# A change to a kernel

A Trainium2 kernel in raw Bass. Each change is traced through the code before it is run; then its result is given, and at the end why.

## The inputs

From the reference program:

~~~python
D_MODEL = 1024
BATCH = 1
SEQ = 256
DEPTH = 1
D_MIX = D_MODEL
CONV_WIDTH = D_MIX // 2
CONV_GROUPS = 8
CONV_K = 3
GLA_WIDTH = D_MIX - CONV_WIDTH
GLA_HEADS = 4
GLA_DV = GLA_WIDTH // GLA_HEADS
GLA_DK = GLA_DV // 2
GLA_RANK = 16
GLA_NORMALIZER = 16.0
GLA_CHUNK = 64
N_EXPERTS = 32
TOP_K = 4
D_FF = D_MODEL
SWIGLU_LIMIT = 7.0
SWIGLU_ALPHA = 1.702
MOE_BLOCK = 256
RMS_EPS = 1e-5
D_IN = 3 * CONV_WIDTH + 2 * GLA_HEADS * GLA_DK + 2 * GLA_WIDTH + GLA_RANK
kernel_name = "hybrid_conv_gla_moe_block"
_drawn_inputs = setup_inputs
def setup_inputs(seed: int = 0) -> dict:
    key = jax.random.key(seed)
    ks = jax.random.split(key, 17)
    f32 = jnp.float32
    def nrm(k, shape, scale):
        return jax.random.normal(k, shape, f32) * scale
    return {
        "x": nrm(ks[0], (BATCH, SEQ, D_MODEL), 1.0),
        "norm_mix_g": 1.0 + nrm(ks[1], (DEPTH, D_MODEL), 0.02),
        "w_in": nrm(ks[2], (DEPTH, D_MODEL, D_IN), D_MODEL ** -0.5),
        "conv_w": nrm(ks[3], (DEPTH, CONV_K, CONV_WIDTH), CONV_K ** -0.5),
        "w_gk_up": nrm(ks[4], (DEPTH, GLA_RANK, GLA_HEADS * GLA_DK), GLA_RANK ** -0.5),
        "b_gk_up": nrm(ks[5], (DEPTH, GLA_HEADS * GLA_DK), 0.1),
        "gla_norm_g": 1.0 + nrm(ks[6], (DEPTH, GLA_DV), 0.02),
        "w_out": nrm(ks[7], (DEPTH, D_MIX, D_MODEL), D_MIX ** -0.5),
        "norm_ffn_g": 1.0 + nrm(ks[8], (DEPTH, D_MODEL), 0.02),
        "w_router": nrm(ks[9], (DEPTH, D_MODEL, N_EXPERTS), D_MODEL ** -0.5),
        "b_router": nrm(ks[10], (DEPTH, N_EXPERTS), 0.01),
        "w_gate_up": nrm(ks[11], (DEPTH, N_EXPERTS, D_MODEL, 2 * D_FF), D_MODEL ** -0.5),
        "b_gate_up": nrm(ks[12], (DEPTH, N_EXPERTS, 2 * D_FF), 0.02),
        "w_down": nrm(ks[13], (DEPTH, N_EXPERTS, D_FF, D_MODEL), D_FF ** -0.5),
        "b_down": nrm(ks[14], (DEPTH, N_EXPERTS, D_MODEL), 0.02),
        "norm_final_g": 1.0 + nrm(ks[15], (D_MODEL,), 0.02),
    }
def setup_inputs(seed=0):
    import zlib
    import numpy as np
    out = dict(_drawn_inputs(seed))
    spreads = {}
    factors = {'gla_norm_g': 3.248,
     'b_router': 2.917,
     'b_gate_up': 6.225,
     'b_down': 7.204,
     'norm_final_g': 2.868}
    for name, (base, spread) in spreads.items():
        noise = np.random.default_rng([zlib.crc32(name.encode()), seed]).standard_normal(out[name].shape)
        drawn = base * np.exp(spread * noise) if base else spread * noise
        out[name] = jnp.asarray(drawn.astype(out[name].dtype))
    for name, factor in factors.items():
        out[name] = (out[name] * factor).astype(out[name].dtype)
    return out
~~~

## The kernel

This version passes the check below. Parts that the changes do not touch are left out, as marked.

~~~python
import numpy as np
import concourse.bass as bass
from concourse import mybir
from contextlib import ExitStack
P = 128
D = 1024
T = 256
TT = T // P
KT = D // P
CONV = 512
CT = CONV // P
TAPS = 3
HEADS = 4
DK = 64
DV = 128
PAIRS = HEADS // 2
CH = 64
NCH = T // CH
RANK = 16
QUAD = 32
# ... lines 21 to 28 left out
BLOCKS = T // SLOTS
EXTRA = T * TOP // SLOTS
# ... lines 31 to 33 left out
COL_BGK, COL_GLA, COL_CONV, COL_FFN = 0, 2, 3, 3 + TAPS * CT
# ... lines 35 to 108 left out
def build(nc, x, x_cols, cols_in, w_qk, w_in, w_gk_down, w_gk_up, w_out, w_router, b_router, w_expert, b_gate_up, w_down_last, b_down, norm_final_g, out):
# ... lines 110 to 119 left out
    with ctx:
        def sem(name):
            return ctx.enter_context(nc.semaphore(name))
# ... lines 123 to 138 left out
        y_t = at("y_t", [P, KT, T], 8192)
# ... lines 140 to 145 left out
        (p_t, bdn, gates_t, bias_t, ident, ones, before, slot1, gates, rank1, chosen, table,
         cols, ss, ss3, rest, root, var, lnv, rstd, tmp2, eps_c, one_c, n_items, cnt, more, block_c, boff_c, exp_c, place, extra1,
         hot, n_f, lmax, four, ngt, ssh, minus_half) = row((
             ("p_t", [P, T], f32), ("bdn", [P, HALF], f32), ("gates_t", [P, TT, P], f32),
             ("bias_t", [P, 2, F // P, E], f32), ("ident", [P, P], f32),
             ("ones", [P, P], f32), ("before", [P, P], f32), ("slot1", [P, P], f32), ("gates", [P, TT, E], f32),
# ... lines 152 to 154 left out
             ("eps_c", [P, 1], f32), ("one_c", [P, 1], f32), ("n_items", [1, 2], i32), ("cnt", [E, 1], f32),
# ... lines 156 to 166 left out
        gk, la, lb, e_neg, e_rem, k_rem, reset, wgk, gkl = row((
            ("gk", [P, PAIRS, T], f32), ("la", [P, PAIRS, T], f32), ("lb", [P, PAIRS, T], f32),
            ("e_neg", [P, PAIRS, T], f32), ("e_rem", [P, PAIRS, T], f32), ("k_rem", [P, PAIRS, T], f32),
            ("reset", [P, PAIRS * NCH, CH], f32), ("wgk", [P, KT, QUAD], f32), ("gkl", [P, T], f32)),
            slot_at(6), slot_end(6))
        qk, k_dec, q_dec, e_pos, k_row, wgu = row((
            ("qk", [P, 2, PAIRS, T], f32), ("k_dec", [P, PAIRS, 2, T], f32), ("q_dec", [P, PAIRS, T], f32),
            ("e_pos", [P, PAIRS, T], f32), ("k_row", [P, TT, PAIRS * P], f32), ("wgu", [P, PAIRS, P], f32)),
            slot_at(7), slot_end(7))
        h_sums = at("h_sums", [P, 4, 4, P], slot_at(6))
        parts_of = at("parts_of", [P, PARTS, 2, P], slot_at(6) + 8192)
        w_sum = at("w_sum", [P, 4, 2 * P], slot_at(6) + 12288)
        v_row, state, sc = row((
            ("v_row", [P, TT, HEADS * DV], f32), ("state", [P, NCH - 1, PAIRS, 2, DV], f32),
            ("sc", [P, TT, HEADS, P], f32)), slot_at(8), slot_end(8))
        g_t, sil, conv, u_t = row((
            ("g_t", [P, HEADS, T], f32), ("sil", [P, HEADS, T], f32), ("conv", [P, CT, T], f32),
# ... lines 184 to 189 stand in the diff
            ("g_h", [P, GPAD + KT * T], f32), ("u_pad", [P, CT, T + TAPS - 1], f32), ("wr", [P, KT, E], f32),
            ("wr_g", [P, KT, E], f32), ("bc", [P, T], f32), ("parts_sb", [P, P], f32),
            ("ident4", [P, E], f32)), slot_at(10), slot_end(10))
        y_sums = at("y_sums", [P, 2, 4, P], slot_at(10) + 4 * (GPAD + KT * T))
        g_mix = g_h[:, 0:KT]
        h_t = g_h[:, GPAD:GPAD + KT * T].rearrange("p (k t) -> p k t", k=KT)
        y_out = at("y_out", [P, TT, D], slot_at(SPARE[0]))
        g_bc = at("g_bc", [P, D], slot_at(SPARE[0]) + 8192)
        slot1x = at("slot1x", [P, BLOCKS, P], slot_at(SPARE[0]) + 12288)
        act_last = at("act_last", [P, F // P, SLOTS], slot_at(SPARE[0]) + 14336)
        x_t_last = at("x_t_last", [P, KT, SLOTS], slot_at(SPARE[1]))
        p_t_last = at("p_t_last", [P, T], slot_at(SPARE[1]) + 2048)
        def act_of(it):
            return act_last if isinstance(it, int) and it == E - 1 else act
        def x_t_of(it):
# ... lines 205 to 207 left out
        bank = [ctx.enter_context(nc.psum_tensor(f"bank{i}", [P, 512], f32)) for i in range(4)]
# ... lines 209 to 231 left out
        s_ol = sem("o_log_ready")
# ... lines 233 to 248 left out
        s_part = sem("block_product_kept")
        s_quad = sem("quadrant_ready")
        s_gk = sem("gk_ready")
        s_gkb = sem("gk_biased")
        s_ln = sem("softplus_ready")
        s_cs = sem("log_sums_ready")
        s_ex = sem("decays_ready")
        s_dec = sem("decayed_ready")
        s_kt = sem("k_transposed")
        s_krow = sem("k_row_ready")
        s_kv = sem("kv_ready")
        s_st = sem("state_ready")
        s_sc = sem("scores_ready")
        s_sck = sem("scores_kept")
        s_mask = sem("scores_masked")
        s_o = sem("o_ready")
# ... lines 265 to 270 stand in the diff
        s_ys = sem("y_sum_ready")
        s_wsum = sem("out_weight_sum_ready")
        s_xo = sem("out_product_added")
        s_op = sem("out_projected")
        s_x2 = sem("x2_ready")
        s_parts = sem("partial_logits_ready")
        s_partk = sem("partial_logits_kept")
        s_id4 = sem("stacked_identity_ready")
        s_lg = sem("logits_ready")
        s_lgk = sem("logits_less_max")
        s_le = sem("logits_exp")
        s_cho = sem("chosen_ready")
        s_rk = sem("ranked")
        s_cnt = sem("counted")
        s_more = sem("more_ready")
# ... lines 286 to 316 left out
        s_zl = sem("last_z_half_ready")
        s_yl = sem("last_half_added")
        s_gb = sem("g_final_broadcast")
        s_gbk = sem("g_final_ready")
        s_xg2 = sem("x3_times_g")
        s_sq = sem("x3_squared")
        s_xgx = sem("x3_times_g_again")
        s_sqx = sem("x3_squared_again")
        s_tot = sem("x3_mean_square_ready")
        s_pow = sem("x3_rstd_ready")
        s_fin = sem("out_ready_dve")
        s_fin1 = sem("out_ready_act")
        s_slot1x = sem("slot_table_ready")
        s_out = sem("out_stored")
        s_dve = sem("dve_step")
# ... lines 332 to 337 stand in the diff
        def chunk_view(c, k):
            return ring[mix_slot(c)][:, :].rearrange("p (k n) -> p k n", k=k)
        def w_block(c, m, half):
            return chunk_view(BLOCKED[c], KT)[:, 4 * half:4 * half + 4, 2 * P * m:2 * P * (m + 1)]
        def h_block(half, t):
            return h_t[:, 4 * half:4 * half + 4, t * P:(t + 1) * P]
        def out_block(m, half):
            k = slice(0, CT) if half else slice(CT, KT)
            return ring[mix_slot(WO)][:, :].rearrange("p (q k c) -> p q k c", q=2, k=KT)[:, m, k, :]
        def y_block(half, t):
            k = slice(0, CT) if half else slice(CT, KT)
            return y_t[:, k, t * P:(t + 1) * P]
        def quad_of(x, m, t):
            return x[:, 2 * m:2 * m + 2, t * P:(t + 1) * P]
        out_a, out_b, out_c, out_d = (bank[i][:, 0:2 * P] for i in (5, 6, 7, 4))
# ... lines 353 to 357 left out
        def _(sp):
            for i, (k0, k1) in enumerate(FIRST_KS):
                c = slice(GPAD + k0 * T if i else 0, GPAD + k1 * T)
# ... lines 361 to 366 left out
            for c in range(1, MIX_CHUNKS):
# ... lines 368 to 372 left out
                if c == VV:
                    h = slice(0, CHUNK // 2)
                    sp.dma_start(ring[mix_slot(VV)][:, h], src[:, h]).then_inc(s_v0, 16)
                    h = slice(CHUNK // 2, CHUNK)
# ... lines 377 to 379 left out
            def load(it, j, e, c=slice(0, CHUNK)):
                at_c = slice(j % 2 * CHUNK + c.start, j % 2 * CHUNK + c.stop)
# ... lines 382 to 392 left out
                                         w_expert[ds(first + odd, 1), i].rearrange("e p n -> p (e n)")).then_inc(
                                             s_slot[signal_slot(InLoop(first, odd), 2 * i)], 16)
            for g in [0, 1, 2, 6, 7, 3, 4, 5] + list(range(8, len(LOAD_ORDER))):
                it, j = LOAD_ORDER[g]
                if it in PAIRED:
                    if g == LOOP_FROM * ITEM_CHUNKS:
                        load_loop()
                    continue
                if g > 0:
                    if g < 5:
                        sp.wait_ge(s_prod, PRODUCTS * g)
                    elif g == 5:
                        sp.wait_ge(s_quad, QUADS * len(BLOCKED))
                    elif g == 6:
                        sp.wait_ge(s_o, 2)
# ... lines 408 to 414 stand in the diff
                    elif g == 10:
                        sp.wait_ge(s_op, 2)
                    elif g == 11:
                        sp.wait_ge(s_lg, 2)
                    elif g not in IN_PARTS:
                        sp.wait_ge(s_used, g - RING + 1)
                    if g in IN_PARTS:
                        parts = IN_PARTS[g]
                        for p in range(parts):
                            if g == 10:
                                if p == 1:
                                    sp.wait_ge(s_op, 3)
                            elif p == parts - 1:
                                sp.wait_ge(s_used, g - RING + 1)
                            elif g == RING:
# ... lines 430 to 432 left out
                            load(it, j, it, slice(p * CHUNK // parts, (p + 1) * CHUNK // parts))
                    elif (it, j) in PIECES:
                        ends = PIECES[it, j]
                        for p in range(len(ends) - 1):
                            c = slice(ends[p], ends[p + 1])
                            at_c = slice(j % 2 * CHUNK + ends[p], j % 2 * CHUNK + ends[p + 1])
# ... lines 439 to 463 left out
        def _(pool):
            steps = [0]
            def link(ins):
                steps[0] += 1
                ins.then_inc(s_pool, 1)
                pool.wait_ge(s_pool, steps[0])
            pool.memset(ones[:, :], 1.0).then_inc(s_ones, 1)
# ... lines 471 to 474 left out
            link(pool.memset(eps_c[:, :], EPS))
# ... lines 476 to 482 left out
            link(pool.affine_select(out=before[:, :], in_=ones[:, :], compare_op=ALU.is_gt, fill=0.0,
# ... lines 484 to 498 left out
            for t in range(TT):
                pool.affine_select(out=sc[:, t, :, :], in_=sc[:, t, :, :], compare_op=ALU.is_ge, fill=0.0,
                                   base=0, pattern=[[0, HEADS], [1, P]], channel_multiplier=-1).then_inc(s_mask, 1)
# ... lines 502 to 505 left out
            for t in range(TT):
                c = slice(t, t + 1)
# ... lines 508 to 510 left out
        def _(act_e):
            act_e.preload_act_table_set("natural_log_exp_and_others")
            for i, (k0, k1) in enumerate(FIRST_KS):
                c = slice(k0 * HALF, k1 * HALF)
# ... lines 515 to 521 left out
            def rsqrt(t, total, plus):
                roots[0] += 1
                c = slice(t, t + 1)
                act_e.activation(lnv[:, c], total, ACT.Ln, scale=1.0 / D, bias=plus).then_inc(s_lv, 1)
                act_e.wait_ge(s_lv, roots[0])
                act_e.activation(root[:, c], lnv[:, c], ACT.Exp, scale=-0.5).then_inc(s_rs, 1)
# ... lines 528 to 530 left out
            square_sum(1, y_t[:, 0:4, :].rearrange("p k t -> p (k t)"))
            for t in range(TT):
                act_e.wait_ge(s_ss, t + 1)
                rsqrt(t, ss[:, t:t + 1], eps_c[:, 0:1])
# ... lines 535 to 537 left out
            for i in range(SPLITS):
                c = slice(i % 2 * HALF, (i % 2 + 1) * HALF)
                act_e.dma_start(bdn[i * E:(i + 1) * E, :], b_down[0][:, c]).then_inc(s_bias, 16)
            def keep_v(n):
                i = PROJ[n][1]
                act_e.wait_ge(s_pj, n + 1)
                act_e.activation(v_row[:, i, :], bank[n % 4][:, :], ACT.Copy, scale=rstd[:, i:i + 1]).then_inc(s_pk, 1)
# ... lines 545 to 547 left out
            act_e.activation(lb[:, :, :], la[:, :, :], ACT.Exp, scale=-1.0).then_inc(s_sp, 1)
            act_e.wait_ge(s_sp, 2)
            act_e.activation(la[:, :, :], lb[:, :, :], ACT.Ln, bias=one_c[:, 0:1]).then_inc(s_ln, 1)
            keep_v(3)
            act_e.wait_ge(s_cs, 1)
            act_e.activation(e_pos[:, :, :], lb[:, :, :], ACT.Exp, scale=1.0 / NORMALIZER).then_inc(s_ex, 1)
            act_e.activation(e_neg[:, :, :], lb[:, :, :], ACT.Exp, scale=-1.0 / NORMALIZER).then_inc(s_ex, 1)
            act_e.activation(e_rem[:, :, :], gk[:, :, :], ACT.Exp, scale=1.0 / NORMALIZER).then_inc(s_ex, 1)
# ... lines 556 to 558 left out
                act_e.copy(parts_of[:, p, :, :], src).then_inc(s_part, 1)
            def keep_parts(c):
                act_e.wait_ge(s_quad, QUADS * c)
                keep_part(c, 0, 1, acc_a)
                keep_part(c, 1, 3, acc_c)
                keep_part(c, 2, 4, acc_d)
                keep_part(c, 3, 5, acc_a)
            keep_parts(0)
            act_e.preload_act_table_set("sigmoid_and_others")
            act_e.wait_ge(s_quad, QUADS)
            act_e.activation(sil[:, :, :], g_t[:, :, :], ACT.Sigmoid).then_inc(s_sg, 1)
            act_e.preload_act_table_set("natural_log_exp_and_others")
            keep_parts(1)
            for i in range(2):
                act_e.wait_ge(s_o, i + 1)
# ... lines 574 to 586 stand in the diff
                c0 = k0 % 4 * P
                act_e.copy(h_t[:, k0:k1, t * P:(t + 1) * P],
                           dst_bank[:, c0:c0 + (k1 - k0) * P].rearrange("p (a t) -> p a t", t=P)).then_inc(s_trA, 1)
            def square_part(i, c0, c1, junk):
                act_e.activation(junk, xs[:, 1, c0:c1], ACT.Square, accum_out=ss3[:, i:i + 1]).then_inc(s_ss, 1)
            keep_x2(0, 0, 0, 4, bank[0])
            keep_x2(1, 1, 0, 4, bank[5])
            act_e.wait_ge(s_xo, 9)
            square_part(0, 0, 512, h_t[:, 4:8, P:T])
            act_e.wait_ge(s_x2, 1)
            square_sum(0, out_sum[:, :, :].rearrange("p k n -> p (k n)"))
            act_e.wait_ge(s_ss, TT + 2)
            rsqrt(0, ss[:, 0:1], eps_c[:, 0:1])
            keep_x2(2, 0, 4, 8, bank[3])
            act_e.wait_ge(s_parts, 1)
# ... lines 602 to 611 left out
            act_e.activation(ex[:, :, :], ex[:, :, :], ACT.Exp).then_inc(s_le, 1)
# ... lines 613 to 619 left out
            def keep_p_t(it):
                act_e.wait_ge(s_pt, it + 1)
                act_e.copy(p_t_of(it)[:, :], bank[3][:, 0:T]).then_inc(s_ptk, 1)
# ... lines 623 to 625 left out
            def sigmoid(it, h):
                act_e.wait_ge(s_gl, it * 2 + (h + 1))
                act_e.activation(act_of(it)[:, 4 * h:4 * h + 4, :], gu_b[:, 0, :, :], ACT.Sigmoid, scale=ALPHA).then_inc(s_sig, 1)
# ... lines 629 to 656 left out
            def squares(h, t, done, junk):
                c = slice(h * QUARTER, (h + 1) * QUARTER)
# ... lines 659 to 694 left out
            def scale(t, c0, c1):
                act_e.activation(y_out[:, t, c0:c1], y_out[:, t, c0:c1], ACT.Copy, scale=rstd[:, t:t + 1]).then_inc(s_fin1, 1)
            act_e.wait_ge(s_xg2, 3)
            act_e.wait_ge(s_pow, 1)
            scale(0, 0, HALF)
            act_e.wait_ge(s_pow, 2)
            scale(1, 0, QUARTER)
            scale(1, HALF, HALF + QUARTER)
        @block.vector
        def _(dve):
            steps = [0]
            def link(ins):
                steps[0] += 1
                ins.then_inc(s_dve, 1)
                dve.wait_ge(s_dve, steps[0])
            made = [0]
            def rstd_of(t, total, plus):
                c = slice(t, t + 1)
                dve.tensor_scalar(var[:, c], total, -0.5 / D, plus, ALU.mult, ALU.add).then_inc(s_rstd, 1)
                dve.wait_ge(s_rs, made[0] // 3 + 1)
                dve.wait_ge(s_rstd, made[0] + 1)
                dve.scalar_tensor_tensor(out=tmp2[:, c], in0=root[:, c], scalar=root[:, c], in1=var[:, c],
                                         op0=ALU.mult, op1=ALU.mult).then_inc(s_rstd, 1)
                dve.wait_ge(s_rstd, made[0] + 2)
                dve.scalar_tensor_tensor(out=rstd[:, c], in0=tmp2[:, c], scalar=1.5, in1=root[:, c],
                                         op0=ALU.add, op1=ALU.mult).then_inc(s_rstd, 1)
                dve.wait_ge(s_rstd, made[0] + 3)
                made[0] += 3
            for i, (k0, k1) in enumerate(FIRST_KS):
                dve.wait_ge(s_xc[i], 16)
                for k in range(k0, k1):
                    dve.tensor_scalar(h_t[:, k, :], h_t[:, k, :], g_mix[:, k:k + 1], None, ALU.mult).then_inc(s_h, 1)
            dve.wait_ge(s_cols, 16)
            dve.wait_ge(s_const, 1)
            for t in range(TT):
                dve.wait_ge(s_ss, t + 1)
                rstd_of(t, ss[:, t:t + 1], -0.5 * EPS)
                dve.tensor_scalar(diag[:, t, :], ident[:, :], rstd[:, t:t + 1], None, ALU.mult).then_inc(s_diag, 1)
            dve.wait_ge(s_bc, 1)
            dve.tensor_copy(bc[:, :], bank[7][:, 0:T]).then_inc(s_bck, 1)
            dve.wait_ge(s_bck, 1)
            def twice(row):
                return row[:, :].rearrange("p (a t) -> p a t", a=1).broadcast_to([P, 2, T])
            def keep_scaled(n):
                what, i = PROJ[n]
                dve.wait_ge(s_pj, n + 1)
                if what == "gk":
                    dve.tensor_tensor(gkl[:, :], bank[n % 4][:, 0:T], bc[:, :], ALU.mult).then_inc(s_pkd, 1)
                    return
                dve.tensor_tensor(qk[:, i, :, :], two_tiles(n), twice(bc), ALU.mult).then_inc(s_pkd, 1)
            def scale_h(t):
                dve.wait_ge(s_pj, PROJ.index((VV, t)) + 1)
                c = slice(t * P, (t + 1) * P)
                dve.tensor_tensor(h_t[:, :, c], h_t[:, :, c], bc[:, c].rearrange("p (k t) -> p k t", k=1).broadcast_to([P, KT, P]),
                                  ALU.mult).then_inc(s_hs, 1)
# ... lines 750 to 756 left out
            def sum_2(c):
                dve.wait_ge(s_sum, SUMS * c + 1)
                dve.wait_ge(s_prod, PRODUCTS * c + 1)
                dve.tensor_tensor(w_block(c, 0, 0), w_sum[:, :, :], w_block(c, 0, 0), ALU.subtract).then_inc(s_sum, 1)
            def sum_4(c):
                dve.wait_ge(s_sum, SUMS * c + 3)
                dve.wait_ge(s_prod, PRODUCTS * c + 2)
                dve.tensor_tensor(w_block(c, 0, 1), w_block(c, 0, 1), w_block(c, 0, 0), ALU.subtract).then_inc(s_sum, 1)
            def quadrant(c, m, t, product, src, part):
                dst = quad_of((g_t, u_t, u_pad[:, :, TAPS - 1:], y_t)[c], m, t)
                dve.wait_ge(s_prod, PRODUCTS * c + product)
                ins = dve.tensor_tensor(dst, src, parts_of[:, part, :, :], ALU.add)
                if BLOCKED[c] in (CC, BB):
                    link(ins)
                    ins = dve.tensor_tensor(dst, dst, quad_of(u_t if BLOCKED[c] == CC else conv, m, t), ALU.mult)
# ... lines 772 to 788 left out
            for a in range(PAIRS):
                ins = dve.tensor_scalar(gk[:, a, :], bank[4][:, a * T:(a + 1) * T], cols[:, a:a + 1], None, ALU.add)
# ... lines 791 to 796 left out
            link(dve.tensor_tensor_scan(out=lb[:, :, :].rearrange("p a t -> p (a t)"),
                                        data0=reset[:, :, :].rearrange("p a t -> p (a t)"),
                                        data1=la[:, :, :].rearrange("p a t -> p (a t)"),
                                        initial=0.0, op0=ALU.mult, op1=ALU.add))
# ... lines 801 to 806 left out
            dve.scalar_tensor_tensor(out=q_dec[:, :, :], in0=qk[:, 0, :, :], scalar=DK ** -0.5, in1=e_pos[:, :, :],
                                     op0=ALU.mult, op1=ALU.mult).then_inc(s_dec, 1)
            dve.wait_ge(s_ex, 2)
            dve.tensor_tensor(k_dec[:, :, 0, :], qk[:, 1, :, :], e_neg[:, :, :], ALU.mult).then_inc(s_dec, 1)
            dve.wait_ge(s_ex, 3)
            dve.tensor_tensor(k_rem[:, :, :], qk[:, 1, :, :], e_rem[:, :, :], ALU.mult).then_inc(s_dec, 1)
# ... lines 813 to 819 left out
            sum_2(0)
# ... lines 821 to 824 left out
            sum_4(0)
# ... lines 826 to 833 left out
            def keep_scores(b):
                dve.wait_ge(s_sc, b + 1)
                src = bank[5 + b][:, :].rearrange("p (a t c) -> p t a c", a=PAIRS, t=TT)
                for c in range(2):
                    r = slice(CH * c, CH * (c + 1))
                    dve.tensor_copy(sc[r, :, b:HEADS:2, r], src[r, :, :, r]).then_inc(s_sck, 1)
            for n in range(NCH - 1):
                dve.wait_ge(s_kv, n + 1)
                kv = bank[(6, 7, 4)[n]][:, :].rearrange("p (a b v) -> p a b v", a=PAIRS, b=2)
                for b in range(2):
                    r = slice(DK * b, DK * (b + 1))
                    if n == 0:
                        ins = dve.tensor_copy(state[r, 0, :, b, :], kv[r, :, b, :])
                    else:
                        for a in range(PAIRS):
                            last = (n + 1) * CH - 1
                            ins = dve.scalar_tensor_tensor(out=state[r, n, a, b, :], in0=state[r, n - 1, a, b, :],
                                                           scalar=e_pos[r, a, last:last + 1], in1=kv[r, a, b, :],
                                                           op0=ALU.mult, op1=ALU.add)
# ... lines 853 to 856 left out
            sum_2(1)
            sum_4(1)
# ... lines 859 to 862 left out
            dve.scalar_tensor_tensor(out=sil[:, :, :], in0=sil[:, :, :], scalar=cols[:, COL_GLA:COL_GLA + 1], in1=g_t[:, :, :],
                                     op0=ALU.mult, op1=ALU.mult).then_inc(s_sil, 1)
# ... lines 865 to 868 left out
            def convolve(i):
                for j in range(TAPS):
                    for c in range(2 * i, 2 * i + 2):
                        w = cols[:, COL_CONV + j * CT + c:COL_CONV + j * CT + c + 1]
                        src = u_pad[:, c, j:j + T]
                        if j == 0:
                            ins = dve.tensor_scalar(conv[:, c, :], src, w, None, ALU.mult)
                        else:
                            ins = dve.scalar_tensor_tensor(out=conv[:, c, :], in0=src, scalar=w, in1=conv[:, c, :],
                                                           op0=ALU.mult, op1=ALU.add)
                    link(ins)
            dve.wait_ge(s_late, 16 * 2)
            dve.tensor_tensor(wr_g[:, :, :], wr[:, :, :],
                              cols[:, COL_FFN:COL_FFN + KT].rearrange("p (k a) -> p k a", a=1).broadcast_to([P, KT, E]),
                              ALU.mult).then_inc(s_wr, 1)
            dve.tensor_reduce(ident4[:, :], ident[:, :].rearrange("p (c e) -> p e c", c=SPLITS), AX.X, ALU.add).then_inc(s_id4, 1)
            dve.wait_ge(s_slot[mix_slot(WO)], 16)
            dve.tensor_tensor(out_sum[:, :, :], out_block(1, 0), out_block(1, 1), ALU.add).then_inc(s_wsum, 1)
            dve.tensor_tensor(out_block(1, 0), out_block(0, 0), out_block(1, 0), ALU.subtract).then_inc(s_wsum, 1)
            sum_2(2)
            sum_4(2)
            dve.wait_ge(s_quad, 2 * QUADS)
            quad_11(2)
            sum_1(3)
            sum_3(3)
            quad_22(2)
            quad_21(2)
            dve.wait_ge(s_quad, 2 * QUADS + 3)
            convolve(1)
# ... lines 898 to 914 stand in the diff
            quad_21(3)
            quad_12(3)
            LAST_BLOCK = PRODUCTS * len(BLOCKED)
            dve.wait_ge(s_quad, QUADS * len(BLOCKED))
            dve.tensor_tensor(h_block(0, 1), y_block(1, 1), y_block(0, 1), ALU.subtract).then_inc(s_ys, 1)
            dve.wait_ge(s_ys, 1)
            dve.tensor_tensor(y_sums[:, 1, :, :], y_block(1, 1), y_sums[:, 0, :, :], ALU.subtract).then_inc(s_ys, 1)
            dve.wait_ge(s_ys, 3)
            dve.wait_ge(s_prod, LAST_BLOCK)
            dve.tensor_tensor(h_block(1, 1), y_block(1, 0), y_sums[:, 1, :, :], ALU.subtract).then_inc(s_ys, 1)
            def add_product(m, t, src):
                c = slice(2 * P * m, 2 * P * (m + 1))
                dve.tensor_tensor(xs[:, t, c], xs[:, t, c], src, ALU.add).then_inc(s_xo, 1)
            dve.wait_ge(s_prod, LAST_BLOCK + 1)
            add_product(0, 0, out_a)
# ... lines 930 to 955 left out
            def choose(t):
                link(dve.scalar_tensor_tensor(out=lg[:, t, :], in0=bank[4][:, t * E:(t + 1) * E], scalar=rstd[:, t:t + 1],
                                              in1=br_bc[:, :], op0=ALU.mult, op1=ALU.add))
# ... lines 959 to 962 left out
            def rank_and_place(t):
                dve.wait_ge(s_rk, t + 1)
                link(dve.scalar_tensor_tensor(out=rank1[:, t, :], in0=bank[5][:, t * E:(t + 1) * E], scalar=1.0,
                                              in1=chosen[:, t, :], op0=ALU.add, op1=ALU.mult))
                dve.tensor_scalar(p_row[:, t, :], slot1[:, 0:SLOTS], rank1[:, t, 0:1], rstd[:, t:t + 1],
                                  ALU.is_equal, ALU.mult).then_inc(s_p0, 1)
# ... lines 969 to 979 left out
            link(dve.tensor_scalar(rest[:, 0:1], rest[:, 1:2], 1.0 / D, EPS, ALU.mult, ALU.add))
            dve.tensor_scalar(rest[:, 1:2], rest[:, 0:1], -0.5, None, ALU.mult).then_inc(s_rest, 1)
# ... lines 982 to 984 left out
            dve.tensor_copy(h_t[:, 6:8, P:T], bank[6][:, 2 * P:4 * P].rearrange("p (a t) -> p a t", a=2)).then_inc(s_trD, 1)
# ... lines 986 to 993 left out
            link(dve.tensor_tensor(ex[:, :, :], ex[:, :, :], chosen[:, :, :], ALU.mult))
            link(dve.tensor_reduce(ngt[:, :], ex[:, :, :], AX.X, ALU.add))
            link(dve.reciprocal(ngt[:, :], ngt[:, :]))
            dve.tensor_tensor(gates[:, :, :], ex[:, :, :],
                              ngt[:, :].rearrange("p (t a) -> p t a", a=1).broadcast_to([P, TT, E]), ALU.mult).then_inc(s_gtk, 1)
            dve.wait_ge(s_gtk, 1)
            def place_rows(e, slots):
                for t in range(TT):
                    dve.tensor_scalar(p_row[:, t, :], slots, rank1[:, t, ds(e, 1)], rstd[:, t:t + 1],
                                      ALU.is_equal, ALU.mult)
            def place_gates(e, slots2):
                for t in range(TT):
                    ins = dve.tensor_scalar(p_gate[:, t, :], slots2, rank1[:, t, ds(e, 1)],
                                            gates[:, t, ds(e, 1)], ALU.is_equal, ALU.mult)
                ins.then_inc(s_p, 1)
            def keep_turned(it):
                dve.wait_ge(s_xT, it + 1)
                g = cols[:, COL_FFN:COL_FFN + KT].rearrange("p (a f s) -> p a f s", a=2, s=1)
                dve.tensor_tensor(x_t_of(it)[:, :, :].rearrange("p (a f) s -> p a f s", a=2),
                                  bank[3][:, :].rearrange("p (f a s) -> p a f s", f=4, a=2),
                                  g.broadcast_to([P, 2, 4, SLOTS]), ALU.mult).then_inc(s_xt, 1)
            dve.tensor_copy(gates4[:, :, :, :], gates[:, :, :].rearrange("p t (a e) -> p t a e", a=1)
                            .broadcast_to([P, TT, SPLITS, E])).then_inc(s_gtk, 1)
            for i in range(2):
                dve.wait_ge((s_xT_a, s_xT)[i], 1)
                f = slice(2 * i, 2 * i + 2)
                dve.tensor_tensor(x_t[:, :, :].rearrange("p (a f) s -> p a f s", a=2)[:, :, f, :],
                                  bank[(2, 4)[i]][:, 0:256].rearrange("p (f a s) -> p a f s", f=2, a=2),
                                  cols[:, COL_FFN:COL_FFN + KT].rearrange("p (a f s) -> p a f s", a=2, s=1)[:, :, f, :]
                                  .broadcast_to([P, 2, 2, SLOTS]), ALU.mult).then_inc((s_xt_a, s_xt)[i], 1)
            place_gates(0, slot1[:, :])
            dve.wait_ge(s_gt, 1)
            dve.tensor_copy(gates_t[:, :, :], bank[6][:, 0:T].rearrange("e (t p) -> e t p", t=TT)).then_inc(s_gtk, 1)
# ... lines 1027 to 1030 left out
            def place_extras():
# ... lines 1032 to 1039 left out
                link(dve.scalar_tensor_tensor(out=place[:, :], in0=place[:, :], scalar=1.0, in1=more[:, :],
                                              op0=ALU.add, op1=ALU.mult))
# ... lines 1042 to 1049 left out
            def activate_half(it, e, h):
# ... lines 1051 to 1062 left out
                dve.scalar_tensor_tensor(out=gu_b[:, 1, :, :], in0=gu_b[:, 1, :, :], scalar=1.0,
                                         in1=gu_b[:, 0, :, :], op0=ALU.add, op1=ALU.mult).then_inc(s_um, 1)
                dve.wait_ge(s_sig, it * 2 + (h + 1))
                dve.wait_ge(s_um, it * 2 + (h + 1))
                dve.tensor_tensor(act_of(it)[:, 4 * h:4 * h + 4, :], act_of(it)[:, 4 * h:4 * h + 4, :], gu_b[:, 1, :, :],
                                  ALU.mult).then_inc(s_av, 1)
# ... lines 1069 to 1092 left out
            def times_g(h, t, done):
                def part(x):
                    return x.rearrange("p (a n) -> p a n", a=2)[:, :, h * QUARTER:(h + 1) * QUARTER]
                dve.tensor_tensor(part(y_out[:, t, :]), y2[t][:, :, h * QUARTER:(h + 1) * QUARTER], part(g_bc[:, :]),
                                  ALU.mult).then_inc(done, 1)
# ... lines 1098 to 1126 left out
            link(dve.tensor_scalar(tmp2[:, :], ssh[:, 0, :], 1.0 / D, EPS, ALU.mult, ALU.add))
            def mean_square(t):
                c = slice(t, t + 1)
                dve.wait_ge(s_sq, 3 + t)
                dve.tensor_scalar(var[:, c], ssh[:, 1, c], 1.0 / D, tmp2[:, c], ALU.mult, ALU.add).then_inc(s_tot, 1)
# ... lines 1132 to 1136 left out
            dve.tensor_scalar(y_out[:, 0, HALF:D], y_out[:, 0, HALF:D], rstd[:, 0:1], None, ALU.mult).then_inc(s_fin, 1)
            dve.wait_ge(s_pow, 2)
            for nn in range(2):
                c0 = nn * HALF + QUARTER
                dve.scalar_tensor_tensor(out=y_out[:, 1, c0:c0 + QUARTER], in0=y2[1][:, nn, QUARTER:HALF], scalar=rstd[:, 1:2],
                                         in1=g_bc[:, c0:c0 + QUARTER], op0=ALU.mult, op1=ALU.mult).then_inc(s_fin, 1)
        @block.tensor
        def _(pe):
            mm = nc.tensor.matmul
            pe.wait_ge(s_ones, 1)
            for _ in range(8):
                mm(bank[7][:, 0:P], ones[:, :], ones[:, :], start=True, stop=True)
            pe.wait_ge(s_const, 1)
            def project_gk():
                pe.wait_ge(s_small, 16 * 2)
                for r in range(KT * QUAD // P):
                    for c in range(P // QUAD):
                        k = r * (P // QUAD) + c
                        ins = mm(bank[2][c * QUAD:(c + 1) * QUAD, 0:T], wgk[:, k, :], h_t[:, k, :],
                                 start=r == 0, stop=r == KT * QUAD // P - 1)
                ins.then_inc(s_pj, 1)
            def project_v(t, ks):
                w = chunk_view(VV, KT)
                for k in ks:
# ... lines 1161 to 1166 left out
                    ins = mm(bank[(3, 0)[t]][:, :], h_t[:, k, t * P:(t + 1) * P], w[:, k, :], start=k == 0, stop=k == KT - 1)
                if KT - 1 in ks:
                    ins.then_inc(s_pj, 1)
            def multiply(acc, w, h, first, last):
                for m in range(2):
                    for k in range(4):
                        ins = mm(acc[:, m, :], w[:, k, m * P:(m + 1) * P], h[:, k, :],
                                 start=first and m == 0 and k == 0, stop=last and k == 3, skip_group_check=True)
                ins.then_inc(s_prod, 1)
            def project_blocked(c):
                quads, parts, sums = QUADS * c, PARTS * c, SUMS * c
                pe.wait_ge(s_slot[mix_slot(BLOCKED[c])], 16)
                if c == 0:
                    pe.wait_ge(s_pkd, 3)
                    pe.wait_ge(s_hs, 1)
                else:
                    pe.wait_ge(s_part, parts)
                    pe.wait_ge(s_quad, quads - 3)
                multiply(acc_a, w_block(c, 0, 0), h_block(0, 0), True, False)
                multiply(acc_b, w_block(c, 0, 1), h_block(1, 0), True, True)
                pe.wait_ge(s_sum, sums + 1)
                if c == 0:
                    pe.wait_ge(s_pk, 1)
                    pe.wait_ge(s_ts, 1)
# ... lines 1191 to 1196 stand in the diff
                    pe.wait_ge(s_ts, 2)
                multiply(acc_d, w_block(c, 1, 0), h_sums[:, 1, :, :], True, False)
                pe.wait_ge(s_sum, sums + 3)
                pe.wait_ge(s_part, parts + 1)
                if c == 0:
                    pe.wait_ge(s_ts, 3)
                multiply(acc_a, w_block(c, 0, 0), h_sums[:, 2, :, :], False, True)
                pe.wait_ge(s_part, parts + 3)
                if c == 0:
                    pe.wait_ge(s_ts, 4)
                multiply(acc_d, w_block(c, 1, 1), h_sums[:, 3, :, :], False, True)
                pe.wait_ge(s_sum, sums + 4)
                if c == 1:
                    pe.wait_ge(s_st, 3)
                elif c == 3:
                    pe.wait_ge(s_slot[mix_slot(WO)], 16)
                multiply(acc_c, w_block(c, 0, 1), h_block(1, 1), False, True)
            def project_qk(ms, ks):
                w = chunk_view(QK, KT)
                for k in ks:
                    pe.wait_ge(s_h, k + 1)
                    for m in ms:
                        ins = mm(bank[m // 2][:, m % 2 * T:(m % 2 + 1) * T], w[:, k, m * P:(m + 1) * P], h_t[:, k, :],
# ... lines 1220 to 1230 left out
            for t in range(TT):
                ins = mm(bank[7][:, t * P:(t + 1) * P], ones[:, :], diag[:, t, :], start=True, stop=True)
# ... lines 1233 to 1235 left out
            for a in range(PAIRS):
                ins = mm(bank[4][:, a * T:(a + 1) * T], wgu[:, a, :], gkl[:, :], start=True, stop=True)
# ... lines 1238 to 1248 left out
            def outer(n, a):
                r = slice(CH * (n % 2), CH * (n % 2 + 1))
                for b in range(2):
                    h = 2 * a + b
                    ins = mm(bank[(6, 7, 4)[n]][DK * b:DK * (b + 1), h * DV:(h + 1) * DV],
                             k_row[r, n // 2, a * P + b * DK:a * P + (b + 1) * DK],
                             v_row[r, n // 2, h * DV:(h + 1) * DV], start=True, stop=True)
# ... lines 1256 to 1262 left out
            for b in range(2):
                if b == 1:
                    pe.wait_ge(s_st, 1)
                r = slice(DK * b, DK * (b + 1))
                for a in range(PAIRS):
                    for t in range(TT):
                        for c in range(2):
                            c0 = (a * TT + t) * P + c * CH
                            tokens = slice(t * P + c * CH, t * P + (c + 1) * CH)
                            ins = mm(bank[5 + b][c * CH:(c + 1) * CH, c0:c0 + CH], k_dec[r, a, 0, tokens],
# ... lines 1273 to 1275 left out
            pe.wait_ge(s_mask, 2)
            for b in range(2):
                for a in range(PAIRS):
                    for t in range(TT):
                        h = 2 * a + b
                        c0 = a * T + t * P
                        mm(bank[(7, 4)[b]][:, c0:c0 + P], v_row[:, t, h * DV:(h + 1) * DV], sc[:, t, h, :],
                           start=a == 0 and t == 0, stop=False, skip_group_check=True)
            for a in range(PAIRS):
                for n in range(1, NCH):
                    for b in range(2):
                        r = slice(DK * b, DK * (b + 1))
                        c0 = a * T + n * CH
                        ins = mm(bank[(7, 4)[b]][:, c0:c0 + CH], state[r, n - 1, a, b, :], q_dec[r, a, n * CH:(n + 1) * CH],
                                 start=False, stop=a == 1 and n == NCH - 1, skip_group_check=True)
# ... lines 1291 to 1302 stand in the diff
            def multiply_rows(acc, y, w, first, last):
                for k in range(CT):
                    ins = mm(acc, y[:, k, :], w[:, k, :], start=first and k == 0, stop=last and k == CT - 1, skip_group_check=True)
                ins.then_inc(s_prod, 1)
            def out_project_blocked():
                multiply_rows(out_a, y_block(0, 0), out_block(0, 0), True, False)
                pe.wait_ge(s_wsum, 1)
                pe.wait_ge(s_ys, 1)
                multiply_rows(out_c, y_sums[:, 0, :, :], out_sum, True, False)
                pe.wait_ge(s_quad, QUADS * 3 + 3)
                multiply_rows(out_b, y_block(1, 0), out_block(0, 1), True, True)
                pe.wait_ge(s_wsum, 2)
                pe.wait_ge(s_ys, 2)
                multiply_rows(out_d, h_block(0, 1), out_block(1, 0), True, False)
                pe.wait_ge(s_ys, 3)
# ... lines 1318 to 1326 left out
            def out_project(t, q, js):
# ... lines 1328 to 1332 left out
                for k in js:
                    ins = mm(dst[:, c0:c0 + 256], y_t[:, k, t * P:(t + 1) * P], w[:, k, :], start=k == 0, stop=k == KT - 1)
# ... lines 1335 to 1341 left out
            def logits(t, k0, k1):
                for k in range(k0, k1):
                    ins = mm(bank[4][:, t * E:(t + 1) * E], h_t[:, k, t * P:(t + 1) * P], wr_g[:, k, :],
# ... lines 1345 to 1347 left out
            def logits_in_parts():
                for i in range(KT // SPLITS):
                    for c in range(SPLITS):
                        k = i * SPLITS + c
                        ins = mm(bank[4][c * E:(c + 1) * E, P:2 * P], wr_g[:, k, :], h_t[:, k, 0:P],
                                 start=i == 0, stop=i == KT // SPLITS - 1)
                ins.then_inc(s_parts, 1)
            def sum_parts():
                pe.wait_ge(s_partk, 1)
                mm(bank[4][:, 0:E], parts_sb[:, :], ident4[:, :], start=True, stop=True).then_inc(s_lg, 1)
            def gather(ts=range(TT)):
                for t in ts:
                    for a in range(2):
                        ins = mm(bank[3][a * SLOTS:(a + 1) * SLOTS, :], p_row[:, t, :], xs[:, t, a * HALF:(a + 1) * HALF],
# ... lines 1362 to 1388 left out
            mm(bank[5][:, 0:E], before[:, :], chosen[:, 0, :], start=True, stop=True).then_inc(s_rk, 1)
# ... lines 1390 to 1399 left out
            mm(bank[5][:, E:2 * E], ones[:, :], chosen[:, 0, :], start=True, stop=False)
            gather([0])
            pe.wait_ge(s_cho, 2)
            mm(bank[5][:, E:2 * E], before[:, :], chosen[:, 1, :], start=False, stop=True).then_inc(s_rk, 1)
            for t in range(TT):
                ins = mm(bank[7][0:E, 256:257], chosen[:, t, :], ones[:, 0:1], start=t == 0, stop=t == TT - 1)
# ... lines 1406 to 1429 left out
            def count_extras():
                pe.wait_ge(s_more, 1)
                mm(bank[3][0:E, 0:nb], before[0:E, 0:E], more[:, :], start=True, stop=True)
                mm(bank[3][0:E, nb:2 * nb], ones[0:E, 0:E], more[:, :], start=True, stop=True)
                mm(bank[3][0:1, 64:64 + nb], ones[0:E, 0:1], more[:, :], start=True, stop=True).then_inc(s_pref, 1)
            def fill_table():
                pe.wait_ge(s_hot, 1)
                for a in range(2):
                    for b in range(nb):
                        ins = mm(bank[3][0:1, 128 + a * EXTRA:128 + (a + 1) * EXTRA],
# ... lines 1440 to 1442 left out
            def start_sums():
                pe.wait_ge(s_gtk, 3)
                pe.wait_ge(s_bias, 16 * (1 + SPLITS))
                for t in range(TT):
                    for nn in range(2):
                        i = 2 * t + nn
                        mm(y_ps[t][nn][:, :], gates_t[i * E:(i + 1) * E, t, :], bdn[i * E:(i + 1) * E, :],
                           start=False, stop=False, skip_group_check=True, tile_position=(i * E, 0))
            def gate_up(it, j, ks):
# ... lines 1452 to 1456 left out
                for kk in ks:
# ... lines 1458 to 1462 left out
                    for a in range(2):
                        ins = mm(bank[h][a * SLOTS:(a + 1) * SLOTS, :], x_t_of(it)[:, k, :], w[:, kk, a, :],
# ... lines 1465 to 1471 left out
            def down(it, j, ks):
# ... lines 1473 to 1476 left out
                for kk in ks:
# ... lines 1478 to 1480 left out
                    for a in range(2):
                        ins = mm(bank[0][a * SLOTS:(a + 1) * SLOTS, :], act_of(it)[:, k, :], w[:, kk, a, :],
# ... lines 1483 to 1508 left out
            def scatter(it):
# ... lines 1510 to 1514 left out
                for t in range(TT):
                    for nn in range(2):
                        r = slice(nn * SLOTS, (nn + 1) * SLOTS)
                        mm(y_ps[t][nn][:, :], p_t_of(it)[r, t * P:(t + 1) * P], z[r, :],
                           start=first, stop=False, skip_group_check=True).then_inc(s_y, 1)
            def products(it, following):
# ... lines 1521 to 1555 left out
                if known in ROWS_AT:
                    t = ROWS_AT.index(known)
                    for nn in range(2):
                        mm(y_ps[t][nn][:, :], ident[:, :], xs[:, t, nn * HALF:(nn + 1) * HALF],
                           start=False, stop=False, skip_group_check=True)
            def broadcast_g(h):
                for k in range(4 * h, 4 * h + 4):
                    ins = mm(bank[3][:, k % 4 * P:(k % 4 + 1) * P], ident[0:KT, k:k + 1].broadcast_to([KT, P]), g8[:, :],
                             start=True, stop=True)
                ins.then_inc(s_gb, 1)
            def down_half(h, ks):
                w = ring[expert_slot(E - 1, 4 + h)][:, :].rearrange("p (k a n) -> p k a n", k=KT, a=2)
                for k in ks:
                    if k * BY_K in PIECES[E - 1, 4 + h]:
                        pe.wait_ge(s_piece[E - 1, 4 + h][PIECES[E - 1, 4 + h].index(k * BY_K)], 16)
                    for a in range(2):
                        ins = mm(bank[1 - h][a * SLOTS:(a + 1) * SLOTS, 0:QUARTER], act_last[:, k, :], w[:, k, a, :],
                                 start=k == 0, stop=k == KT - 1)
                return ins
            def scatter_half(h, done):
                for t in range(TT):
                    for nn in range(2):
                        r = slice(nn * SLOTS, (nn + 1) * SLOTS)
                        c = slice(h * QUARTER, (h + 1) * QUARTER)
                        mm(y_ps[t][nn][:, c], p_t_last[r, t * P:(t + 1) * P], z[r, c],
# ... lines 1581 to 1649 left out
def _lay_out(inputs):
# ... lines 1651 to 1656 left out
    g_mix = np.pad(np.asarray(inputs["norm_mix_g"]).reshape(KT, P).T, ((0, 0), (0, GPAD - KT)))
    columns = np.asarray(inputs["x"])[0].T.reshape(KT, P, T).transpose(1, 0, 2).reshape(P, KT * T)
    first = [np.concatenate([g_mix, columns[:, 0:FIRST_KS[0][1] * T]], axis=1)]
    laid["x_cols"] = np.concatenate([b.reshape(-1) for b in first + [columns[:, k0 * T:k1 * T] for k0, k1 in FIRST_KS[1:]]])
    down = np.zeros((P, KT, QUAD), w.dtype)
    down[:, :, 0:RANK] = w[:, :, 6 * CONV:6 * CONV + RANK]
    laid["w_gk_down"] = down.reshape(P, KT * QUAD)
    up = np.zeros((P // QUAD, QUAD, HEADS * DK), w.dtype)
    up[:, 0:RANK] = np.asarray(inputs["w_gk_up"])[0]
    laid["w_gk_up"] = up.reshape(P, HEADS * DK)
# ... lines 1667 to 1679 left out
def kernel(**inputs):
# ... lines 1681 to 1691 left out
    args.append(nc.dram_tensor("out", (1, T, D), _mybir.dt.float32, kind="ExternalOutput").ap())
# ... lines 1693 to 1695 left out
~~~

## The check

Each version is built for the chip and then run in the instruction-level simulator with its race detector on. The run must end, and the outputs must be finite and agree with the reference within bounds. A version can fail by a data race, a semaphore race, a deadlock, NaN or inf, wrong values, a read of memory that it has not written, or a refusal by the build. The simulator fills memory that was never written with NaN and refuses most reads of bytes that still belong to an earlier tile.

## Change 1, to the kernel above

~~~diff
--- before.py
+++ after.py
@@ -184,6 +184,7 @@
             ("u_t", [P, CT, T], f32)), slot_at(9), slot_end(9))
         o_r = g_t
         o_sq = y_t[:, 0:CT, :]
+        root_o = y_t[:, CT, :]
         junk = at("junk", [P, D], slot_at(9))
         diag = at("diag", [P, TT, P], slot_at(9) + 2 * 4096)
         g_h, u_pad, wr, wr_g, bc, parts_sb, ident4 = row((
@@ -265,6 +266,8 @@
         s_osq = sem("o_squared")
         s_ms = sem("o_mean_ready")
         s_or = sem("o_rsqrt_ready")
+        s_orb = sem("o_rsqrt_spread")
+        s_osil = sem("o_times_silu_ready")
         s_sg = sem("sigmoid_of_g_ready")
         s_sil = sem("silu_ready")
         s_ygla = sem("y_gla_ready")
@@ -332,6 +335,7 @@
         s_pool = sem("pool_step")
         PROJ = [(QK, 0), (QK, 1), ("gk", 0), (VV, 0), (VV, 1)]
         OUT_BANK = (1, 2, 7)
+        ROOT_BANK = (6, 5, 7, 4)
         TURN_BANK = ((0, 3), (5, 6))
         def two_tiles(n):
             return bank[n % 4][:, :].rearrange("p (a t) -> p a t", a=2)
@@ -408,7 +412,7 @@
                     elif g == 7:
                         sp.wait_ge(s_o, 2)
                     elif g == 8:
-                        sp.wait_ge(s_ygla, 2)
+                        sp.wait_ge(s_ygla, HEADS)
                         sp.wait_ge(s_quad, QUADS * len(BLOCKED))
                     elif g == 9:
                         sp.wait_ge(s_prod, PRODUCTS * (len(BLOCKED) + 1))
@@ -574,13 +578,10 @@
                 act_e.activation(o_sq[:, 2 * i:2 * i + 2, :], bank[(7, 4)[i]][:, :].rearrange("p (a t) -> p a t", a=2),
                                  ACT.Square).then_inc(s_osq, 1)
             keep_parts(2)
-            for i in range(2):
-                act_e.wait_ge(s_ms, i + 1)
-                o = o_r[:, 2 * i:2 * i + 2, :]
-                act_e.activation(o, bank[5 + i][:, :].rearrange("p (a t) -> p a t", a=2), ACT.Ln,
-                                 scale=1.0 / DV, bias=eps_c[:, 0:1]).then_inc(s_ol, 1)
-                act_e.wait_ge(s_ol, i + 1)
-                act_e.activation(o, o, ACT.Exp, scale=-0.5).then_inc(s_or, 1)
+            act_e.wait_ge(s_ms, 1)
+            act_e.activation(root_o, bank[5][:, 0:T], ACT.Ln, scale=1.0 / DV, bias=eps_c[:, 0:1]).then_inc(s_ol, 1)
+            act_e.wait_ge(s_ol, 1)
+            act_e.activation(root_o, root_o, ACT.Exp, scale=-0.5).then_inc(s_or, 1)
             keep_parts(3)
             def keep_x2(n, t, k0, k1, dst_bank):
                 act_e.wait_ge(s_tr, n + 1)
@@ -898,17 +899,20 @@
             quad_12(2)
             dve.wait_ge(s_quad, 2 * QUADS + 4)
             convolve(0)
-            sum_2(3)
-            sum_4(3)
             dve.wait_ge(s_sil, 1)
             for i in range(2):
                 r = slice(2 * i, 2 * i + 2)
-                dve.wait_ge(s_or, i + 1)
-                link(dve.tensor_tensor(o_r[:, r, :], bank[(7, 4)[i]][:, :].rearrange("p (a t) -> p a t", a=2),
-                                       o_r[:, r, :], ALU.mult))
-                dve.tensor_tensor(y_t[:, CT + i:KT:2, :], o_r[:, r, :], sil[:, i:HEADS:2, :],
-                                  ALU.mult).then_inc(s_ygla, 1)
-            dve.wait_ge(s_ygla, 2)
+                dve.wait_ge(s_o, i + 1)
+                dve.tensor_tensor(o_r[:, r, :], bank[(7, 4)[i]][:, :].rearrange("p (a t) -> p a t", a=2), sil[:, i:HEADS:2, :],
+                                  ALU.mult).then_inc(s_osil, 1)
+            sum_2(3)
+            sum_4(3)
+            dve.wait_ge(s_osil, 2)
+            dve.wait_ge(s_orb, HEADS)
+            for h in range(HEADS):
+                dve.scalar_tensor_tensor(out=y_t[:, CT + h // 2 + 2 * (h % 2), :], in0=o_r[:, h, :], scalar=1.0 / QUAD,
+                                         in1=bank[ROOT_BANK[h]][:, 0:T], op0=ALU.mult, op1=ALU.mult).then_inc(s_ygla, 1)
+            dve.wait_ge(s_ygla, HEADS)
             dve.tensor_tensor(y_sums[:, 0, :, :], y_block(0, 1), y_block(0, 0), ALU.subtract).then_inc(s_ys, 1)
             quad_11(3)
             quad_22(3)
@@ -1191,6 +1195,8 @@
                 else:
                     pe.wait_ge(s_quad, quads)
                 multiply(acc_c, w_sum, h_sums[:, 0, :, :], True, False)
+                if c == 3:
+                    spread_o_roots()
                 pe.wait_ge(s_sum, sums + 2)
                 if c == 0:
                     pe.wait_ge(s_pk, 2)
@@ -1291,12 +1297,19 @@
                         if a == 1 and n == NCH - 1:
                             ins.then_inc(s_o, 1)
             project_blocked(2)
-            for i in range(2):
-                pe.wait_ge(s_osq, i + 1)
-                mm(bank[5 + i][:, :], ones[:, :], o_sq[:, 2 * i:2 * i + 2, :].rearrange("p a t -> p (a t)"),
-                   start=True, stop=True).then_inc(s_ms, 1)
+            pe.wait_ge(s_osq, 2)
+            for h in range(HEADS):
+                ins = mm(bank[5][h * QUAD:(h + 1) * QUAD, 0:T], ones[:, 0:QUAD], o_sq[:, h, :], start=True, stop=True)
+            ins.then_inc(s_ms, 1)
+            def spread_o_roots():
+                pe.wait_ge(s_or, 1)
+                pe.wait_ge(s_osil, 2)
+                for h in range(HEADS):
+                    r = slice(h * QUAD, (h + 1) * QUAD)
+                    mm(bank[ROOT_BANK[h]][:, 0:T], ones[r, :], root_o[r, :],
+                       start=True, stop=True, tile_position=(h * QUAD, 0)).then_inc(s_orb, 1)
             project_blocked(3)
-            pe.wait_ge(s_ygla, 2)
+            pe.wait_ge(s_ygla, HEADS)
             def idle(n):
                 for _ in range(n):
                     mm(bank[1][:, 0:P], ones[:, :], before[:, :], start=True, stop=True)
~~~

### Trace

1. Hunks in order.
 - Aliases: `root_o = y_t[:, CT, :]`, tile 4 of y_t.
 - Semaphores: `s_orb` and `s_osil` are added.
 - `ROOT_BANK = (6, 5, 7, 4)` is added.
 - SP: g == 8 waits `s_ygla` for HEADS = 4 instead of 2.
 - ACT: two Ln/Exp pairs over banks 5 and 6 into o_r become one pair over bank 5, columns 0:256, into root_o.
 - DVE: o times sil goes into o_r (g_t) before `sum_2(3)` and `sum_4(3)`. Four multiplies by ROOT_BANK then write y_t tiles 4..7.
 - PE in `project_blocked`: `spread_o_roots()` runs after the acc_c product when c == 3.
 - PE mean squares: four 32-row outputs go to bank 5. The spread has four K = 32 matmuls. The later wait becomes `s_ygla` 4.

2. Mean-square values. `mm(bank[5][h * QUAD:(h + 1) * QUAD, 0:T], ones[:, 0:QUAD], o_sq[:, h, :])` has K = 128, M = 32, N = 256. For h = 0 partitions 0:32 get head 0's sum, and for h = 3 partitions 96:128 get head 3's. Does a later start=True clear an earlier head? The Trainium skill's PSUM page limits the clear to bank times written quadrant, and each h owns one quadrant. ACT reads `bank[5][:, 0:T]`, whose 128 partitions and 256 columns are all written.

3. Operand legality of the spread. `ones[r, :]` and `root_o[r, :]` both start at partition 32h, the output has 128 partitions, and tile_position is (32h, 0). `start_sums` uses the same form with `tile_position=(i * E, 0)`. Different row tiles of one tiling mode must not write one bank and quadrant together; ROOT_BANK gives four distinct banks, so none share.

4. Spread arithmetic. Contracting 32 equal rows with ones gives 32 times the root, and `scalar=1.0 / QUAD` undoes it. The Ln uses scale 1/DV and eps as before, and the Exp uses -0.5.

5. Head mapping. The old slice `y_t[:, CT + i:KT:2, :]` puts o_r tile 2i+j at CT+i+2j. The new index `CT + h // 2 + 2 * (h % 2)` gives 4, 6, 5, 7 for h = 0..3; the old one gives 4, 6 for i = 0 and 5, 7 for i = 1. The sil slice `i:HEADS:2` is unchanged. Values agree.

6. root_o against y_t tile 4. At h = 0 DVE writes exactly root_o's bytes. Are all four spread matmuls finished reading? DVE first passes `dve.wait_ge(s_orb, HEADS)`, and each matmul increments s_orb on completion, so four means four. ACT's in-place Exp waits `s_ol` 1, and PE waits `s_or` 1. root_o is outside o_sq (tiles 0:4), so PE's o_sq reads are untouched. Formerly tiles 4..7 were first written for the GLA output later on. The printed earlier use of y_t is the square_sum junk in tiles 0:4. Lines 140 to 145 are left out and might place something else there; nothing printed shows it.

7. Quadrants of c = 3 write y_t tiles 0:4, the bytes of o_sq. The removed DVE waits on `s_or` used to guard this. Now `s_orb` 4 follows PE's wait on `s_or`, which follows `s_ms`, incremented on the last matmul that reads o_sq; matmuls complete in program order. quad_11(3) comes after that DVE wait, so the guard remains.

8. New early DVE read of banks 7 and 4. ACT's Square reads the same banks, and two engines reading one bank and quadrant collide. DVE waits only `s_o` i+1, not `s_osq`. Is Square finished? DVE has already run the quads of c = 2. `quadrant` waits on `s_prod`, and PE's late products of c = 2 sit behind `pe.wait_ge(s_part, parts + 3)`. Those s_part increments come from ACT copies in `keep_parts(2)`, issued after both Squares on ACT's strict FIFO. The exact product numbers in quad_12(2) are in left-out lines 772 to 788. A c = 2 quadrant also needs ACT's parts_of copies, each behind the Squares, so every quadrant of c = 2 carries the order. The collision has an ordering chain.

9. Is PE finished writing banks 7 and 4? `s_o` 1 comes from b = 0's final matmul in bank 7 and `s_o` 2 from b = 1's in bank 4. Both pairings match `(7, 4)[i]`.

10. Spread writes to banks 7 and 4. DVE's reads are covered by `s_osil` 2. ACT's Square reads are covered by s_or, which comes after s_ms, which needs `s_osq` 2. Bank 5: the Ln read ends before `s_ol`, hence before `s_or`. Bank 6: its last printed reader is keep_scores(1), and PE passed `s_mask` 2 afterwards, since Pool masks the kept sc.

11. Could acc_a..acc_d live in banks 4..7, so that the spread destroys an open sum? The alias lines are left out. In the passing version o stays in banks 7 and 4 until DVE reads it after sum_4(3), while all of c = 3's first products run. Banks 5 and 6 hold mean squares with no PE wait for their Ln before c = 3's products. So the accumulators sit in banks 0..3, which also fits the QK, gk and V evacuation waits at c = 0. The spread leaves them alone.

12. o_r aliases g_t. The write follows `dve.wait_ge(s_sil, 1)`, and sil's producer is the last reader of g_t; ACT's Sigmoid came earlier. In the final loop `s_osil` 2 covers the read-after-write on DVE.

13. Waiting order. PE at c = 3 stops in the spread for `s_or` 1 and `s_osil` 2. ACT reaches Exp after keep_parts(2) and `s_ms` 1, which PE issued before c = 3. DVE reaches s_osil after the quads of c = 2 and convolve(0), with sum_1(3) and sum_3(3) already done. Neither needs a product of c = 3 beyond what PE has already issued. Next, `s_sum` sums+2 is met by sum_1 and sum_3; sum_2(3) needs product 1 and sum_4(3) product 2, both issued before the spread. DVE then waits `s_orb` 4, which PE supplies. ACT's keep_parts(3) comes after s_or, as before. No cycle.

14. Later reuse. `out_project_blocked` starts in bank 5 after `pe.wait_ge(s_ygla, HEADS)`, so all four root banks have been read. SP at g == 8 waits for 4, covering every g_t and sil read. y_sums also waits for HEADS. The four increments match every printed wait.

15. DVE operands. The tensor_tensor has one PSUM input and sil; the scalar_tensor_tensor has o_r in SBUF and one PSUM bank. Both stay within one PSUM input. `spread_o_roots` is defined before `project_blocked(3)` calls it, and c = 0..2 never call it.

16. Weighing. No fault was found. The riskiest access is DVE's early read of banks 7 and 4 beside ACT's Square. It is closed by the s_part copies of `keep_parts(2)` behind the Squares, which the c = 2 quadrants consume. What remains uncertain is the left-out lines around y_t and the quad helpers. The forecast is a pass.

Verdict before the run: it passes the check (chance of passing: 87 in 100).

### Result

The version passed the check. It also gave the right result on a Trainium2 chip.

## Why change 1 passed

A near version failed with a data race:

~~~text
RaceCondition: Single-core race (core 0)
WRITE(y_t_56) without proper synchronization with prior op READ(y_t_56) which is PE instruction #318, but this WRITE is only synchronized with PE instructions through #317.
Prior Instruction I-2110 :  PE Matmult out=[dt.float32@y0_set+512:[[1024, 128], [1, 256]]] in=[dt.float32@y_t_56_set+66560:[[2048, 32], [1, 256]], dt.float32@ones_71_set+4096:[[128, 32], [1, 128]]] start_tensor_calc=True stop_tensor_calc=True tile_size=(32, 128) tile_position=(32, 0)  update:S[o_rsqrt_spread]++1
[cut]
~~~

From that version to this one:

~~~diff
--- before.py
+++ after.py
@@ -909,6 +909,6 @@
             sum_4(3)
             dve.wait_ge(s_osil, 2)
+            dve.wait_ge(s_orb, HEADS)
             for h in range(HEADS):
-                dve.wait_ge(s_orb, h + 1)
                 dve.scalar_tensor_tensor(out=y_t[:, CT + h // 2 + 2 * (h % 2), :], in0=o_r[:, h, :], scalar=1.0 / QUAD,
                                          in1=bank[ROOT_BANK[h]][:, 0:T], op0=ALU.mult, op1=ALU.mult).then_inc(s_ygla, 1)
~~~

The easiest place to break is `y_t` tile 4. `root_o = y_t[:, CT, :]` packs all four heads' roots, 32 partitions each, and the h = 0 multiply writes `y_t[:, CT + h // 2 + 2 * (h % 2), :]`, which is tile 4 on all 128 partitions. That single write destroys the roots of heads 1, 2 and 3 as well. It is safe only once all four spread matmuls have read `root_o[r, :]`. Each adds one to `s_orb`, so `dve.wait_ge(s_orb, HEADS)` before the loop supplies that order.

The near version waited `h + 1` inside the loop. Its first write followed one increment only. The message shows this: the write is synchronized with PE through #317, not with the read by #318. I-2110 has `tile_position=(32, 0)` and updates `o_rsqrt_spread`, so it is head 1's spread. The writer is not named; it is likely the h = 0 multiply. A late matmul there could read product values instead of roots (not run).

The rule comes from the code and the message: where only waits order an overwrite behind another engine's reads, they must cover every such reader of the bytes overwritten, not only the producer of this trip's operand. Both this version's simulator run and its chip run were right.

The trace in hindsight. The forecast was right. Step 6 decided it: it saw that the h = 0 write lands on `root_o` and closed it with the wait for four. Recounted: tile order 4, 6, 5, 7; `s_orb`, `s_ygla` each reach 4; `s_sum` sums+2 comes from `sum_1(3)` and `sum_3(3)`.

Step 11 placed the accumulators by inference, since the alias lines are left out; step 8 leaned on unprinted quad helpers, though the printed `pe.wait_ge(s_part, parts + 1)` supports its chain; step 6 left open what else may lie on `y_t`. The pass settles these doubts for the checker, and the chip run gave the right result. Step 16 named the read of banks 7 and 4 as riskiest, whereas the near version's run broke on the access of step 6.

To carry over. When a loop's source is packed into a buffer that the same loop overwrites, check that the wait before the first write counts every reader of those bytes on all partitions, not only the reader feeding that trip.
